# A change to a kernel

A Trainium2 kernel in Tile. Each change is traced through the code before it is run; then its result is given, and at the end why.

## The inputs

From the reference program:

~~~python
D_MODEL = 1024
BATCH = 1
SEQ = 256
DEPTH = 2
GRID_W = 64
CTX_LEN = 256
EPS = 1e-6
ROPE_BASE = 10000.0
N_MOD = 9
N_MOD_CTX_LAST = 5
N_BRANCH = 4
BRANCH_W = 512
FFN_HIDDEN = 2816
MLA_HEADS = 4
MLA_NOPE = 128
MLA_ROPE = 64
MLA_V = 128
MLA_Q_RANK = 256
MLA_KV_RANK = 256
MLA_BLOCK = 128
HY_W = 512
HY_EMB = 33
HY_FILT = 64
HY_SHORT = 3
HY_FAST_PCT = 0.3
HY_SLOW_PCT = 1.5
HY_TARGET = 1e-2
S5_W = 512
S5_H = 16
S5_G = S5_W // S5_H
S5_P = 64
NA_HEADS = 8
NA_DIM = 64
NA_WIN_R = 8
NA_WIN_C = 16
IN_SPLITS = (MLA_KV_RANK, MLA_ROPE, NA_HEADS * NA_DIM, NA_HEADS * NA_DIM, S5_W,
             MLA_Q_RANK, NA_HEADS * NA_DIM, 3 * HY_W, N_BRANCH * D_MODEL)
N_KV_SIDE = 5
N_IN = sum(IN_SPLITS)
N_CTX_COLS = sum(IN_SPLITS[:N_KV_SIDE])
kernel_name = 'hybrid_mla_hyena_s5_natten_block'
~~~

The reference program's inputs, by name, type and shape:

~~~text
x: float32 [1, 256, 1024]
c: float32 [1, 1024]
ctx: float32 [1, 256, 1024]
c_ctx: float32 [1024]
w_mod: float32 [2, 1024, 9216]
b_mod: float32 [2, 9216]
norm_g: float32 [2, 6, 1024]
ffn_w_in: float32 [2, 2, 1024, 5632]
ffn_w_out: float32 [2, 2, 2816, 1024]
w_in: float32 [2, 1024, 8256]
mla_g_q: float32 [2, 256]
mla_g_kv: float32 [2, 256]
mla_w_uq: float32 [2, 256, 4, 192]
mla_w_ukv: float32 [2, 256, 4, 256]
na_rpb: float32 [2, 8, 15, 31]
hy_conv_w: float32 [2, 3, 1536]
hy_conv_b: float32 [2, 1536]
hy_bias: float32 [2, 512]
hy_w1: float32 [2, 33, 64]
hy_b1: float32 [2, 64]
hy_freq1: float32 [2, 64]
hy_w2: float32 [2, 64, 64]
hy_b2: float32 [2, 64]
hy_freq2: float32 [2, 64]
hy_w3: float32 [2, 64, 1024]
s5_lam_re: float32 [2, 2, 32, 64]
s5_lam_im: float32 [2, 2, 32, 64]
s5_log_dt: float32 [2, 2, 32]
s5_b_re: float32 [2, 2, 32, 64, 16]
s5_b_im: float32 [2, 2, 32, 64, 16]
s5_c_re: float32 [2, 2, 32, 16, 64]
s5_c_im: float32 [2, 2, 32, 16, 64]
s5_d: float32 [2, 512]
s5_w_glu: float32 [2, 512, 1024]
s5_b_glu: float32 [2, 1024]
w_branch: float32 [2, 4, 512, 1024]
w_out: float32 [2, 1024, 1024]
~~~

## The kernel

This version passes the check below. Parts that the changes do not touch are left out, as marked.

~~~python
import math
from contextlib import ExitStack
import numpy as np
import concourse.bass as bass
import concourse.tile as tile
from concourse import mybir
from concourse.masks import make_identity
F32 = mybir.dt.float32
F32R = mybir.dt.float32r
BF16 = mybir.dt.bfloat16
AF = mybir.ActivationFunctionType
ALU = mybir.AluOpType
AX = mybir.AxisListType
P = 128
D = 1024
KT = 8
L = 2
NF = 22
NTOK = 512
EPS = 1e-6
EBASE = float(np.float32(np.e))
RMS_D = 32.0
Z_CKV, Z_KR, Z_NK, Z_U, Z_CQ, Z_NQ, Z_HY, Z_GATE = 0, 2, 3, 7, 11, 13, 17, 29
def _rope_swap():
    i = np.arange(64).reshape(2, 2, 16)
    return i[:, ::-1, :].reshape(64)
# ... lines 27 to 64 left out
NFIN = 6
RAW0 = 8
def layout(i):
# ... lines 68 to 78 left out
    def outw(w, nk):
        s = w.shape[:-2]
        ns = len(s)
        r = w.reshape(s + (nk, P, 2, 512))
        na = (nk - NFIN) // 2
        a = r[..., : 2 * na, :, :, :].reshape(s + (na, 2, P, 2, 512))
        pre = tuple(range(ns))
        a = a.transpose(pre + (ns + 3, ns, ns + 2, ns + 1, ns + 4))
        b = w.reshape(s + (nk, P, D))[..., nk - NFIN :, :, :]
        return a, b
# ... lines 89 to 91 left out
    cuts = np.cumsum([0, 256, 64, 512, 512, 512, 256, 512, 1536, 4096])
    part = lambda a: w[:, :, cuts[a] : cuts[a + 1]]
    kr = part(1)
    fm = np.concatenate(
# ... lines 96 to 115 left out
    def sp(a):
        return a.reshape(L, 2, 2, 8, 2, 64).transpose(4, 5, 0, 3, 1, 2).reshape(P, 64)
    dt = np.broadcast_to(i["s5_log_dt"][..., None], (L, 2, 32, 64))
    o["s5p"] = np.stack([sp(i["s5_lam_re"]), sp(i["s5_lam_im"]), sp(dt)], 1)
    def bp(a):
        return a.reshape(L, 2, 2, 8, 2, 64, 16).transpose(0, 3, 4, 5, 1, 2, 6)
    def cp(a):
        return a.reshape(L, 2, 2, 8, 2, 16, 64).transpose(0, 3, 4, 6, 1, 2, 5)
# ... lines 124 to 134 left out
def build(tc, A):
    nc = tc.nc
    V, S, G, T = nc.vector, nc.scalar, nc.gpsimd, nc.tensor
    st = ExitStack()
    PS = bass.MemoryType.PSUM
    def pool(stack, name, bufs=1, space=None, side=None):
        if space is None:
            return stack.enter_context(tc.tile_pool(name=name, bufs=bufs, side=side, reuse_waits="tile"))
        return stack.enter_context(tc.tile_pool(name=name, bufs=bufs, space=space))
    def dma(o, i):
        return nc.sync.dma_start(o, i)
    def after(*ins):
        stack = ExitStack()
        for i in ins:
            stack.enter_context(tc.issue_after(i.ins))
        return stack
    with st, tc.manual_schedule(engines={mybir.EngineType.PE}):
        cp = pool(st, "cp")
        hp = pool(st, "hp")
        wp = pool(st, "wp", 3)
        rp = pool(st, "rp", 4)
        sp = pool(st, "sp", 2)
        psa = pool(st, "psa", 4, PS)
        psy = pool(st, "psy", 4, PS)
        dp = pool(st, "dp", 1, bass.MemoryType.DRAM)
        ident = cp.tile([P, P], F32, name="ident")
        make_identity(nc, ident)
        mhalf = cp.tile([P, 4], F32, name="mhalf")
        V.memset(mhalf, -0.5)
        ones = cp.tile([P, 1], F32, name="ones")
        V.memset(ones, 1.0)
        xd = [dp.tile([P, D], F32, name=f"xd{t}") for t in range(4)]
        actd = [dp.tile([1, D], F32, name=f"actd{s}") for s in range(2)]
        def cmul(E, o_r, o_i, ar, ai, br, bi, tmp):
            E.tensor_tensor(o_r, ar, br, op=ALU.mult)
            E.tensor_tensor(tmp, ai, bi, op=ALU.mult)
            E.tensor_tensor(o_r, o_r, tmp, op=ALU.subtract)
            E.tensor_tensor(o_i, ar, bi, op=ALU.mult)
            E.tensor_tensor(tmp, ai, br, op=ALU.mult)
            E.tensor_tensor(o_i, o_i, tmp, op=ALU.add)
        def wchunk(src, shape, place=None):
            w = rp.tile(shape, F32, tag="raw", name="raw")
            dma(w, src)
            wh = place() if place else wp.tile(shape, F32R, tag="wh", name="wh")
            wl = place() if place else wp.tile(shape, F32R, tag="wl", name="wl")
            S.activation(wh, w, AF.Copy)
            V.tensor_tensor(wl, w, wh.bitcast(F32), op=ALU.subtract)
            return wh, wl
        def mm3(out, terms):
            n = len(terms)
            for i, (lh, ll, rh, rl) in enumerate(terms):
                T.matmul(out, lhsT=lh, rhs=rh, start=i == 0, stop=False)
                T.matmul(out, lhsT=lh, rhs=rl, start=False, stop=False)
                T.matmul(out, lhsT=ll, rhs=rh, start=False, stop=i == n - 1)
        def split(hi, lo, src, scale=1.0):
            S.activation(hi, src, AF.Copy, scale=scale)
            if scale == 1.0:
                V.tensor_tensor(lo, src, hi.bitcast(F32), op=ALU.subtract)
            else:
                V.scalar_tensor_tensor(lo, src, scale, hi.bitcast(F32), op0=ALU.mult, op1=ALU.subtract)
        mark = {}
        def rstd(ss0, ss1, n, w=1):
            v = sp.tile([P, 4], F32, tag="v", name="v", bufs=4)
            r = sp.tile([P, 4], F32, tag="r", name="r", bufs=4)
            if ss1 is None:
                V.tensor_scalar(v[:, :w], ss0, n * EPS, None, op0=ALU.add)
            else:
                V.scalar_tensor_tensor(v[:, :w], ss0, n * EPS, ss1, op0=ALU.add, op1=ALU.add)
            mark["pool"] = G.tensor_tensor(r[:, :w], v[:, :w], mhalf[:, :w], op=ALU.pow)
            return r
        md = [cp.tile([P, 2, 72], F32, name=f"md{l}") for l in range(L)]
        ngt = [cp.tile([P, 6, KT], F32, name=f"ng{l}") for l in range(L)]
        bmt = [cp.tile([P, 72], F32, name=f"bm{l}") for l in range(L)]
# ... lines 208 to 210 left out
        def mod_steps(l, js, act, raw=None):
            if callable(act):
                act = act()
            for j in js:
                ss = [1] if l == 1 and j >= 5 else [0, 1]
                for k in range(KT):
                    w = raw() if raw else rp.tile([P, D], F32, tag="raw", name="raw")
                    dma(w, A["wmod"][l, j, k])
                    c = j * KT + k
                    if 0 in ss or k % 2 == 0:
                        jk = sp.tile([P, D], BF16, tag="sq", name="jk", bufs=1)
                        V.scalar_tensor_tensor(
                            jk, w, 0.5, act[1], op0=ALU.mult, op1=ALU.mult, accum_out=md[l][:, 1, c : c + 1]
                        )
                    if 0 in ss or k % 2:
                        s = ss[0]
                        G.tensor_tensor(w, w, act[s], op=ALU.mult)
                        S.activation(w, w, AF.Copy, scale=0.5, accum_out=md[l][:, s, c : c + 1])
                    if k == KT - 1:
                        for s in ss:
                            m = md[l][:, s, j * KT : (j + 1) * KT]
                            V.tensor_tensor(m, m, bmt[l][:, j * KT : (j + 1) * KT], op=ALU.add)
                    yield
        def pre_coeff(l, base, gi, streams):
            a = cp.tile([P, 2, KT], F32, tag="pa", name="pa", bufs=2)
            for s in streams:
                V.scalar_tensor_tensor(
                    a[:, s], md[l][:, s, (base + 1) * KT : (base + 2) * KT], 1.0, ngt[l][:, gi], op0=ALU.add, op1=ALU.mult
                )
                V.tensor_scalar(a[:, s], a[:, s], RMS_D, None, op0=ALU.mult)
            return lambda s, k: (a[:, s, k : k + 1], md[l][:, s, base * KT + k : base * KT + k + 1])
        def gate_rows(l, base, gi, fac, streams):
            gr = cp.tile([P, 2, D], F32, tag="grow", name="grow", bufs=1)
            gc = cp.tile([P, 2, KT], F32, tag="gc", name="gc", bufs=2)
            for s in streams:
                V.scalar_tensor_tensor(
                    gc[:, s], md[l][:, s, (base + 2) * KT : (base + 3) * KT], fac * RMS_D, ngt[l][:, gi], op0=ALU.mult, op1=ALU.mult
                )
                for hf in range(2):
                    ps = psy.tile([P, 512], F32, tag="py", name="psg")
                    for j in range(4):
                        T.matmul(
                            ps[:, j * P : (j + 1) * P],
                            lhsT=gc[:, s, hf * 4 + j : hf * 4 + j + 1].to_broadcast([P, P]),
                            rhs=ident,
                            start=True,
                            stop=True,
                        )
                    S.activation(gr[:, s, hf * 512 : (hf + 1) * 512], ps, AF.Copy)
            return gr
        def new_h():
            hh = hp.tile([P, KT, NTOK], F32R, tag="hh", name="hh")
            hl = hp.tile([P, KT, NTOK], F32R, tag="hl", name="hl")
            return hh, hl
        def sumsq(ss, j, src):
            jk = sp.tile([P, D], BF16, tag="sq", name="sq", bufs=1)
            S.activation(jk[:, :512], src, AF.Square, accum_out=ss[:, j : j + 1])
        def norm_rows(xr, ss):
            r = rstd(ss[:, 0:1], ss[:, 1:2], D)
            xn = [sp.tile([P, 512], F32, tag="xn", name="xn", bufs=4) for _ in range(2)]
            V.tensor_scalar(xn[0], xr[:, :512], r[:, :1], None, op0=ALU.mult)
            S.activation(xn[1], xr[:, 512:], AF.Copy, scale=r[:, :1])
            return xn
        def norm_turn(xn):
            pts = [psa.tile([P, 512], F32, tag="pa", name="pt"), psy.tile([P, 512], F32, tag="py", name="pt")]
            for hf in range(2):
                for j in range(4):
                    T.transpose(pts[hf][:, j * P : (j + 1) * P], xn[hf][:, j * P : (j + 1) * P], ident)
            return pts
        def norm_cols(pts, t, coeff, h):
# ... lines 281 to 283 left out
            for hf in range(2):
                h3 = sp.tile([P, 4, P], F32, tag="h3", name="h3")
# ... lines 286 to 295 left out
                else:
                    mark["act"] = S.activation(hh[:, ks, c], h3, AF.Copy)
                mark["dve"] = V.tensor_tensor(hl[:, ks, c], h3, hh[:, ks, c].bitcast(F32), op=ALU.subtract)
        def boundary(m, ys, xr, nxt):
            s, gr = m // 2, nxt["gr"]
            ss = sp.tile([P, 2], F32, tag="ss2", name="ss2", bufs=4)
            tt = []
            for d in range(2):
                sumsq(ss, d, ys[d])
                tt.append(sp.tile([P, 512], F32, tag="t", name="tt"))
                V.tensor_tensor(tt[d], ys[d], gr[:, s, d * 512 : (d + 1) * 512], op=ALU.mult)
            r = rstd(ss[:, 0:1], ss[:, 1:2], D)
            s2 = sp.tile([P, 2], F32, tag="ss2", name="ss3", bufs=4)
            for d in range(2):
                dd = slice(d * 512, (d + 1) * 512)
                V.scalar_tensor_tensor(xr[:, dd], tt[d], r[:, :1], xr[:, dd], op0=ALU.mult, op1=ALU.add)
                if nxt["out"] is None:
                    sumsq(s2, d, xr[:, dd])
            if nxt["out"] is not None:
                dma(nxt["out"][m - 2], xr)
                return None
            xn = norm_rows(xr, s2)
            if m in nxt["keep"]:
                dma(xd[m], xr)
            def turn():
                norm_cols(norm_turn(xn), m, nxt["coeff"], nxt["h"])
            return turn
        def outproj(lhs, nk, wa, wb, toks, nxt, xpool2, place, step=lambda: None):
            na = (nk - NFIN) // 2
            ys = {}
            def om(m, d, kt, rh, rl):
                lh, ll = lhs(kt, m)
                o = ys[m][d]
                T.matmul(o, lhsT=lh, rhs=rh, start=kt == 0, stop=False)
                T.matmul(o, lhsT=lh, rhs=rl, start=False, stop=False)
                T.matmul(o, lhsT=ll, rhs=rh, start=False, stop=kt == nk - 1)
            for m in toks:
                ys[m] = [None, None]
            for d in range(2):
                for m in toks:
                    pl, tg = (psy, "py") if d == 0 else (psa, "pa")
                    ys[m][d] = pl.tile([P, 512], F32, tag=tg, name="y")
                for c in range(na):
# ... lines 339 to 343 left out
            W = [wchunk(wb[c], [P, D], place) for c in range(NFIN)]
            turns = []
            for i, m in enumerate(toks):
                xr = (xpool2() if i < 2 else xp).tile([P, D], F32, tag="xr", name="xr", bufs=2)
                dma(xr, nxt["src"][m])
                for d in range(2):
                    dd = slice(d * 512, (d + 1) * 512)
                    for c in range(NFIN):
                        om(m, d, nk - NFIN + c, W[c][0][:, dd], W[c][1][:, dd])
                    if i >= 2 and d == 0:
                        turns[i - 2]()
                turns.append(boundary(m, ys[m], xr, nxt))
            if nxt["out"] is not None:
                return []
            if len(toks) == 2:
# ... lines 359 to 362 left out
        LAT, CTX = slice(256, 512), slice(0, 256)
        def front(units, late):
            units[0](LAT)
            late[0]()
            units[1](LAT)
            late[1]()
            units[2](LAT)
            for u in units:
                u(CTX)
        def ffn(l, i, h, late, toks, nxt, gp, step, rows, fill):
            hh, hl = h
            g = []
            cs_all = slice(min(toks) * P, NTOK)
            def unit(f, ab):
                box = []
                def run(cs):
                    if not box:
                        box.append(wchunk(A["fin"][l, i, f, ab], [P, KT, P]))
                        box.append(psa.tile([P, 512], F32, tag="pa", name="pin"))
                    (wh, wl), ps = box
                    c = cs or cs_all
                    mm3(ps[:, c], [(wh[:, k], wl[:, k], hh[:, k, c], hl[:, k, c]) for k in range(KT)])
                    return ps
                return run
            def gate(f, ps):
                t = sp.tile([P, 512], F32, tag="t", name="t")
                S.activation(t[:, cs_all], ps[0][:, cs_all], AF.Tanh, scale=0.5)
                V.scalar_tensor_tensor(t[:, cs_all], t[:, cs_all], 1.0, ps[0][:, cs_all], op0=ALU.add, op1=ALU.mult)
                V.scalar_tensor_tensor(t[:, cs_all], t[:, cs_all], 0.5, ps[1][:, cs_all], op0=ALU.mult, op1=ALU.mult)
                gg = gp(f // 8).tile([P, 2, 512], F32R, tag="gg", name="gg", bufs=min(8, NF - f // 8 * 8))
                split(gg[:, 0, cs_all], gg[:, 1, cs_all], t[:, cs_all])
                g.append((gg[:, 0], gg[:, 1]))
            for f in range(NF):
                u = [unit(f, ab) for ab in range(2)]
                if late and f == 0:
                    u2 = [unit(1, ab) for ab in range(2)]
                    pss = []
                    def keep(v):
                        def run(cs):
                            ps = v(cs)
                            if cs is CTX:
                                pss.append(ps)
                                if len(pss) == 2:
                                    gate(0, pss)
                        return run
                    front([keep(u[0]), keep(u[1]), keep(u2[0])], late)
                elif late and f == 1:
                    gate(1, [pss[2], u2[1](None)])
                else:
                    gate(f, [v(None) for v in u])
                step()
                if f == NF - 3:
                    nxt["gr"] = rows()
            def lhs(kt, m):
                ms = slice(m * P, (m + 1) * P)
                return g[kt][0][:, ms], g[kt][1][:, ms]
            n_ = [0]
            def place():
                n_[0] += 1
                return gp((n_[0] - 1) // 8).tile([P, 2, 512], F32R, tag="gg", name="wf", bufs=8).rearrange("p a b -> p (a b)")
            fill()
            return outproj(lhs, NF, A["foa"][l, i], A["fob"][l, i], toks, nxt, lambda: gp(3), place, step)
        xp = pool(st, "xp", 2)
        xsrc = [A["ctx"][0], A["ctx"][1], A["x"][0], A["x"][1]]
        TALL = [2, 3, 0, 1]
        TLAT = [2, 3]
        def act_load():
            a = [xp.tile([P, D], F32, tag="xr", name="act") for _ in range(2)]
            for s in range(2):
                dma(a[s], actd[s].to_broadcast([P, D]))
            return a
        s5d = [dp.tile([P, 32, S5_TAB], F32, name=f"s5d{l}") for l in range(L)]
        Hd = [dp.tile([P, 4, 512], F32, name=f"Hd{l}") for l in range(L)]
        def stepper(gens, n, skip=0):
            todo = [g for g in gens]
            state = {"left": n, "count": sum(c for _, c in todo), "skip": skip}
            def step():
                if state["skip"]:
                    state["skip"] -= 1
                    return
                k = -(-state["count"] // max(state["left"], 1))
                state["left"] -= 1
                for _ in range(k):
                    while todo:
                        try:
                            next(todo[0][0])
                            state["count"] -= 1
                            break
                        except StopIteration:
                            todo.pop(0)
            return step
        class Gates:
            def __init__(self, stack, name, before=None):
                self.stack, self.name, self.before, self.pools = stack, name, before or {}, []
            def __call__(self, i):
                while len(self.pools) <= i:
                    n = len(self.pools)
                    if n in self.before:
                        self.before[n]()
                    self.pools.append(pool(self.stack, f"gp{self.name}{n}"))
                return self.pools[i]
        with ExitStack() as fs:
            with ExitStack() as s0:
                tp = pool(s0, "start")
                act = [tp.tile([P, D], F32, name=f"act{s}") for s in range(2)]
                acf = tp.tile([P, 2, KT], F32, name="acf")
                dma(acf, A["ccf"])
                acg = tp.tile([P, 2, KT], F32, name="acg")
                S.activation(acg, acf, AF.Tanh, scale=0.5)
                V.scalar_tensor_tensor(acf, acg, 1.0, acf, op0=ALU.add, op1=ALU.mult)
                for s in range(2):
                    for hf in range(2):
                        ps = psa.tile([P, 512], F32, tag="pa", name="psr")
# ... lines 476 to 486 left out
                for t in TALL:
                    xs0[t] = tp.tile([P, D], F32, name=f"x0_{t}")
                raw0 = lambda: tp.tile([P, D], F32, tag="raw0", name="raw0", bufs=RAW0)
                ms0 = mod_steps(0, [0], act, raw0)
                pm = [psy.tile([P, 512], F32, tag="py", name="pm1") for _ in range(2)]
                def rows0(t, load=True):
                    if load:
                        dma(xs0[t], xsrc[t])
                    ss = sp.tile([P, 2], F32, tag="ss2", name="ss2", bufs=4)
                    for d in range(2):
                        sumsq(ss, d, xs0[t][:, d * 512 : (d + 1) * 512])
                    xn0[t] = norm_rows(xs0[t], ss)
                for k in range(KT):
                    next(ms0)
                    w = raw0()
                    mark["sp"] = dma(w, A["wm1"][k])
                    for d in range(2):
                        T.matmul(
                            pm[d][0:2], lhsT=acf[:, :, k], rhs=w[:, d * 512 : (d + 1) * 512], start=k == 0, stop=k == KT - 1
                        )
                    if k in (1, 3):
                        rows0(TALL[k // 2])
                    if k in (5, 6):
                        pt0[TALL[k - 5]] = norm_turn(xn0[TALL[k - 5]])
                row = tp.tile([2, D], F32, name="mrow")
                for d in range(2):
                    S.activation(row[:, d * 512 : (d + 1) * 512], pm[d][0:2], AF.Copy, scale=0.5)
                pmt = psy.tile([P, 512], F32, tag="py", name="pmt")
# ... lines 515 to 521 left out
                for t in TLAT:
                    norm_cols(pt0[t], t, co, h)
                late = []
                with after(mark["sp"]):
                    for t in TALL[2:]:
                        dma(xs0[t], xsrc[t])
                for t in TALL[2:]:
                    with after(mark["act"], mark["dve"]):
                        rows0(t, False)
                    late.append(lambda t=t: norm_cols(norm_turn(xn0[t]), t, co, h))
            nxt = {}
            gp = Gates(fs, "A")
            gp(0)
            with ExitStack() as s1:
                tp5 = pool(s1, "s5s")
                with tc.high_priority(offset=-300), after(mark["sp"], mark["pool"], mark["dve"]):
                    setup_s5(tc, A, s5d, tp5, dma, cmul)
            gp(1)
            hs = ExitStack()
            hyp = hs.enter_context(tc.tile_pool(name="hym", bufs=1, reuse_waits="tile"))
            def close_hy():
                for _ in hyg:
                    pass
                hs.close()
            gp.before[2] = close_hy
            hyg = hyena_filters(tc, A, hyp, psy, Hd, dma)
            def fill0():
                nxt.update(src=xsrc, out=None, keep=TALL, coeff=pre_coeff(0, 3, 2, [0, 1]), h=new_h())
            acts = []
            def acts0():
                if not acts:
                    with after(mark["sp"]):
                        acts.extend(act_load())
                return acts
            st0 = stepper([(mod_steps(0, [2, 3, 4], acts0), 24), (mod_steps(0, [5, 6, 7, 8], acts0), 32)], 33, 3)
            def step0():
                st0()
                with after(mark["sp"], mark["dve"]):
                    next(hyg, None)
            late = ffn(0, 0, h, late, TALL, nxt, gp, step0, lambda: gate_rows(0, 0, 1, 0.5, [0, 1]), fill0)
            h = nxt["h"]
        E = dict(locals())
        for l in range(L):
            last = l == L - 1
            toks = TLAT if last else TALL
            streams = [1] if last else [0, 1]
            nx = dict(src=xd, out=None, keep=toks)
            late = mixer(E, l, h, late, toks, streams, nx)
            h = nx["h"]
            with ExitStack() as fs:
                gp = Gates(fs, f"B{l}")
                if last:
                    n3 = dict(src=xd, out=A["out"], keep=[])
                    ffn(l, 1, h, late, toks, n3, gp, lambda: None, lambda: gate_rows(l, 6, 5, 0.5, streams), lambda: None)
                else:
                    n3 = dict(src=xd, out=None, keep=TALL)
                    def fill1():
                        n3.update(coeff=pre_coeff(1, 0, 0, [0, 1]), h=new_h())
                    st1 = stepper([(mod_steps(1, [0, 1, 2, 3, 4], act_load), 40)], 32, 2)
                    late = ffn(l, 1, h, late, toks, n3, gp, st1, lambda: gate_rows(l, 6, 5, 0.5, streams), fill1)
                    h = n3["h"]
            if not last:
                with ExitStack() as fs:
                    gp = Gates(fs, "C")
                    n4 = dict(src=xd, out=None, keep=TLAT)
                    def fill2():
                        n4.update(coeff=pre_coeff(1, 3, 2, [0, 1]), h=new_h())
                    st2 = stepper([(mod_steps(1, [5, 6, 7, 8], act_load), 32)], 32, 2)
                    late = ffn(1, 0, h, late, TALL, n4, gp, st2, lambda: gate_rows(1, 0, 1, 0.5, [0, 1]), fill2)
                    h = n4["h"]
def sincos(V, sp, name, shape, ang, out_s, out_cm1):
    n = sp.tile(shape, F32, tag=name + "n", name="scn", bufs=1)
    q = sp.tile(shape, F32, tag=name + "q", name="scq", bufs=1)
    z = sp.tile(shape, F32, tag=name + "z", name="scz", bufs=1)
# ... lines 596 to 606 left out
    for _ in range(2):
# ... lines 608 to 611 left out
def reduce2pi(V, n, r, ang):
    magic = 12582912.0
    two_pi = 2.0 * math.pi
    c1 = 6.28125
    c2 = float(np.float32(np.round((two_pi - c1) * 2.0**20) / 2.0**20))
    c3 = float(np.float32(two_pi - c1 - c2))
    V.tensor_scalar(n, ang, float(np.float32(1.0 / two_pi)), magic, op0=ALU.mult, op1=ALU.add)
    V.tensor_scalar(n, n, -magic, None, op0=ALU.add)
    V.scalar_tensor_tensor(r, n, -c1, ang, op0=ALU.mult, op1=ALU.add)
    V.scalar_tensor_tensor(r, n, -c2, r, op0=ALU.mult, op1=ALU.add)
    V.scalar_tensor_tensor(r, n, -c3, r, op0=ALU.mult, op1=ALU.add)
def hyena_filters(tc, A, hp, psy, Hd, dma):
    nc = tc.nc
    V, S, T = nc.vector, nc.scalar, nc.tensor
    zft = hp.tile([33, 256], F32, name="zft")
    dma(zft, A["zft"])
    dft = hp.tile([P, 2, 2, 256], F32, name="dft0")
    dma(dft, A["dftf"])
    dec = hp.tile([P, 2, 512], F32, name="dec0")
    dma(dec, A["decay"])
    for l in range(L):
        hv = hp.tile([64, 4], F32, tag="hv", name="hv")
        dma(hv, A["hv"][l])
        w1 = hp.tile([33, 64], F32, tag="w1", name="w1")
        dma(w1, A["hw1"][l])
        w2 = hp.tile([64, 64], F32, tag="w2", name="w2")
        dma(w2, A["hw2"][l])
        w3 = hp.tile([64, D], F32, tag="w3", name="w3")
        dma(w3, A["hw3"][l])
        hyd = hp.tile([1, 512], F32, tag="hyd", name="hyd")
        dma(hyd, A["hyd"][l])
        if l == 0:
            yield
            yield
        cur = zft
        for i, w in enumerate((w1, w2)):
            ps = psy.tile([P, 512], F32, tag="py", name="psm")
            T.matmul(ps[:64, :256], lhsT=w, rhs=cur, start=True, stop=True)
            a = hp.tile([64, 256], F32, tag="a", name="a")
            n = hp.tile([64, 256], F32, tag="n", name="n")
# ... lines 652 to 656 left out
            cur = hp.tile([64, 256], F32, tag="cur", name="cur")
# ... lines 658 to 660 left out
        for nt in range(2):
            f12 = []
            for j in range(2):
                ps = psy.tile([P, 512], F32, tag="py", name="psm")
                T.matmul(ps, lhsT=cur[:, nt * P : (nt + 1) * P], rhs=w3[:, j * 512 : (j + 1) * 512], start=True, stop=True)
                f = hp.tile([P, 512], F32, tag="f12", name="f12", bufs=2)
                V.tensor_tensor(f, ps, dec[:, nt], op=ALU.mult)
                f12.append(f)
            su = hp.tile([P, 512], F32, tag="su", name="su", bufs=4)
# ... lines 670 to 672 left out
            df = hp.tile([P, 512], F32, tag="su", name="df", bufs=4)
# ... lines 674 to 676 left out
        for ri in range(2):
            for kt in range(2):
                ps = psy.tile([P, 512], F32, tag="py", name="psm")
# ... lines 680 to 683 left out
                H = hp.tile([P, 512], F32, tag="f12", name="H", bufs=2)
                S.activation(H, ps, AF.Copy)
                dma(Hd[l][:, ri * 2 + kt], H)
                yield
S5_TAB = 69
def s5_views(t):
    v = {"wr": t[:, :, 0:8], "wi": t[:, :, 8:16], "vr": t[:, :, 16:25], "vi": t[:, :, 25:34]}
    for i, k in enumerate(("p1r", "p1i", "p8r", "p8i")):
        v[k] = t[:, :, 34 + 8 * i : 42 + 8 * i]
    v.update(kr=t[:, :, 66], ki=t[:, :, 67], r8=t[:, :, 68])
    return v
def setup_s5(tc, A, s5d, tp, dma, cmul):
    nc = tc.nc
    V, S, G = nc.vector, nc.scalar, nc.gpsimd
    C = L * 32
    tab = tp.tile([P, C, S5_TAB], F32, name="s5tab")
    t5 = s5_views(tab)
    kr, ki, r8 = (t5[k] for k in ("kr", "ki", "r8"))
    pw = [tp.tile([P, C, 9], F32, name=f"s5pw{i}") for i in range(2)]
    tl = lambda n: tp.tile([P, C], F32, name="s5s_" + n)
    prm = tp.tile([P, 3, C], F32, name="s5s_prm")
# ... lines 705 to 740 left out
    def powers(tr, ti, zr, zi, n):
# ... lines 742 to 745 left out
        tmp = tp.tile([P, C, 4], F32, tag="s5pt", name="s5pt")
        cr, ci = zr, zi
        for w in (2, 4, 8):
            nr = tp.tile([P, C], F32, tag="s5nr", name="s5nr", bufs=2)
            ni = tp.tile([P, C], F32, tag="s5ni", name="s5ni", bufs=2)
            cmul(V, nr, ni, cr, ci, cr, ci, tmp[:, :, 0])
            cr, ci = nr, ni
            if w < 8:
                bc = lambda x: x.unsqueeze(2).to_broadcast([P, C, w])
                cmul(V, tr[:, :, w : 2 * w], ti[:, :, w : 2 * w], tr[:, :, :w], ti[:, :, :w], bc(cr), bc(ci), tmp[:, :, :w])
            elif n > 8:
# ... lines 757 to 769 left out
    def phases(key):
        for i, c in enumerate("ri"):
            f = pw[i].rearrange("p (a d e) k -> p d a e k", d=2, e=2)
            w = t5[key + c].rearrange("p (a d e) k -> p d a e k", d=2, e=2)
            for e in range(2):
                V.tensor_copy(w[:, 0, :, e], f[:, 0, :, e, 0:8])
                V.tensor_copy(w[:, 1, :, e], f[:, 1, :, e, 7::-1])
# ... lines 777 to 779 left out
    for _ in range(3):
        nr = tp.tile([P, C], F32, tag="s5nr", name="s5nr", bufs=2)
        ni = tp.tile([P, C], F32, tag="s5ni", name="s5ni", bufs=2)
# ... lines 783 to 797 left out
    def __init__(self, gen):
        self.gen, self.at, self.cond, self.done = gen, 0.0, None, False
class Loom:
    def __init__(self):
        self.now = 0.0
    def run(self, lanes, fill=()):
# ... lines 804 to 806 left out
        while not all(x.done for x in lanes):
            live = [x for x in every if not x.done and (x.cond is None or x.cond())]
            ready = [x for x in live if x.at <= self.now]
            x = ready[0] if ready else min(live, key=lambda y: y.at)
            self.now = max(self.now, x.at)
            try:
                r = next(x.gen)
            except StopIteration:
                x.done = True
# ... lines 816 to 818 left out
def mixer(E, l, h, late, toks, streams, nx):
    tc, A = E["tc"], E["A"]
    nc = tc.nc
    V, S, G, T = nc.vector, nc.scalar, nc.gpsimd, nc.tensor
    pool, dma = E["pool"], E["dma"]
    cp, sp, dp, psa, psy = E["cp"], E["sp"], E["dp"], E["psa"], E["psy"]
    wchunk, mm3, split, rstd, cmul = E["wchunk"], E["mm3"], E["split"], E["rstd"], E["cmul"]
    ident, ones, mhalf = E["ident"], E["ones"], E["mhalf"]
    hh, hl = h
    lo = min(toks) * P
    NA = slice(lo, NTOK)
    FULL = slice(0, NTOK)
    nf = 1.0 if lo == 0 else 0.5
    UNIT = 5120.0
    loom = Loom()
    def pa():
        return psa.tile([P, 512], F32, tag="pa", name="pm")
    def py():
        return psy.tile([P, 512], F32, tag="py", name="pn")
    def zunit(ti, full=False):
        box = []
        def run(cs=None):
            if not box:
                box.append(wchunk(A["winf"][l, ti], [P, KT, P]))
                box.append(pa())
            W, ps = box
            c = cs or (FULL if full else NA)
            mm3(ps[:, c], [(W[0][:, k], W[1][:, k], hh[:, k, c], hl[:, k, c]) for k in range(KT)])
            return ps
        return run
    def zfm(ti, full=False):
        return zunit(ti, full)()
    def fine(o, terms, cs):
        n = len(terms)
        for i, (lh, ll, rh, rl) in enumerate(terms):
            T.matmul(o, lhsT=lh, rhs=rh, start=i == 0, stop=False)
            T.matmul(o, lhsT=lh, rhs=rl, start=False, stop=False)
            T.matmul(o, lhsT=ll, rhs=rh, start=False, stop=i == n - 1)
            if i % 2 == 1 and i < n - 1:
                yield UNIT / 4 * (1.0 if cs.stop - cs.start == NTOK else 0.5), 0
    def zfine(ti, cs):
        W = wchunk(A["winf"][l, ti], [P, KT, P])
        ps = pa()
        yield from fine(ps[:, cs], [(W[0][:, k], W[1][:, k], hh[:, k, cs], hl[:, k, cs]) for k in range(KT)], cs)
        return ps
    ms = ExitStack()
    with ms:
        mp = pool(ms, f"mp{l}")
        acc = [None] * KT
        done = set()
        def brt():
            return (
                mp.tile([P, NTOK], F32R, tag="brh", name="brh", bufs=8),
                mp.tile([P, NTOK], F32R, tag="brl", name="brl", bufs=8),
            )
        early = []
        def gates_early(n):
            for j in range(KT):
                ps = yield from zfine(Z_GATE + n * 8 + j, NA)
                tg = acc[j][:, 0:lo]
                S.activation(tg, ps[:, NA], AF.Tanh, scale=0.5)
                early.append(tg)
                yield UNIT / 4 * nf, 0
        def merge(n, br):
            for jp in range(4):
                tgs = []
                for jj in range(2):
# ... lines 886 to 889 left out
                    tg = mp.tile([P, NTOK], F32, tag="tg", name="tg", bufs=2)
# ... lines 891 to 894 left out
                for jj in range(2):
                    j, tg = jp * 2 + jj, tgs[jj]
                    pp = pa()
                    js = slice(jj * P, (jj + 1) * P)
                    yield from fine(
                        pp[:, NA], [(wb[0][:, k, js], wb[1][:, k, js], br[k][0][:, NA], br[k][1][:, NA]) for k in range(4)], NA
                    )
                    if acc[j] is None:
                        acc[j] = mp.tile([P, NTOK], F32, tag="acc", name="acc", bufs=KT)
# ... lines 904 to 912 left out
        ud = dp.tile([P, 32, 64], F32, name=f"ud{l}")
        def fill_lane():
            udv = ud.rearrange("(s h) g c -> g h s c", h=16)
            for q in range(4):
                ps = yield from zfine(Z_U + q, FULL)
                u = sp.tile([P, 8, 64], F32, tag="t", name="u")
# ... lines 919 to 925 left out
            for n, k in ((0, "a"), (3, "d"), (1, "b")):
                yield 0, 0, lambda: k in br
                yield from merge(n, br[k])
                done.add(k)
# ... lines 930 to 933 left out
        def softmax(ps, nk, pool_, tag):
            nm = sp.tile([P, 1], F32, tag="nm", name="nm", bufs=4)
            V.tensor_reduce(nm, ps[:, :nk], AX.X, ALU.max, negate=True)
            pr = pool_.tile([P, NTOK], F32, tag=tag, name="pr", bufs=2)
            sm = sp.tile([P, 1], F32, tag="sm", name="sm", bufs=4)
            S.activation(pr[:, :nk], ps[:, :nk], AF.Exp, bias=nm, accum_out=sm)
            rs = sp.tile([P, 1], F32, tag="rs", name="rs", bufs=4)
            V.reciprocal(rs, sm)
            V.tensor_scalar(pr[:, :nk], pr[:, :nk], rs, None, op0=ALU.mult)
            return pr
        def turned(pr, nk, pool_):
            pt = py()
            for k in range(nk // P):
                T.transpose(pt[:, k * P : (k + 1) * P], pr[:, k * P : (k + 1) * P], ident)
            ptS = pool_.tile([P, NTOK], F32, tag="pts", name="pts", bufs=2)
            S.activation(ptS[:, :nk], pt[:, :nk], AF.Copy)
            return ptS
        with ExitStack() as as_:
            ap = pool(as_, f"ap{l}")
            rope = ap.tile([P, 256], F32, name="rope")
            dma(rope, A["rope"])
            gq = ap.tile([P, 2], F32, name="gq")
            dma(gq, A["gq"][l])
            V.tensor_scalar(gq, gq, 16.0, None, op0=ALU.mult)
            gkv = ap.tile([P, 2], F32, name="gkv")
            dma(gkv, A["gkv"][l])
            V.tensor_scalar(gkv, gkv, 16.0, None, op0=ALU.mult)
            mask = ap.tile([P, 256], F32, name="mask")
            dma(mask, A["mask"])
            mscale = float(192.0**-0.5)
            def rope_evac(out, ps, b, cs, scale):
                rows = slice(b, b + 64)
                if cs.start == 0:
                    S.activation(out[rows, 0:256], ps[0:64, 0:256], AF.Copy, scale=scale)
                tmp = sp.tile([P, 512], F32, tag="t", name="rt")[:, :256]
                V.scalar_tensor_tensor(out[rows, 256:512], ps[0:64, 256:512], scale, rope[0:64], op0=ALU.mult, op1=ALU.mult)
                V.scalar_tensor_tensor(tmp[rows], ps[64:128, 256:512], scale, rope[64:128], op0=ALU.mult, op1=ALU.mult)
                V.tensor_tensor(out[rows, 256:512], out[rows, 256:512], tmp[rows], op=ALU.add)
            def squares(pss, cs):
                ck, sqs = [], []
                for ps in pss:
                    c = ap.tile([P, NTOK], F32, tag="ck", name="ck", bufs=2)
                    S.activation(c[:, cs], ps[:, cs], AF.Copy)
                    q = sp.tile([P, NTOK], F32, tag="h3", name="t")
                    S.activation(q[:, cs], ps[:, cs], AF.Square)
                    ck.append(c)
                    sqs.append(q)
                return ck, sqs
            def sums(sqs, t0):
                pss = py()
                for t in range(t0, 4):
                    for i in range(2):
                        T.matmul(pss[:, t : t + 1], lhsT=sqs[i][:, t * P : (t + 1) * P], rhs=ones, start=i == 0, stop=i == 1)
                sv = sp.tile([P, 4], F32, tag="sv", name="sv")
                S.activation(sv[:, t0:4], pss[:, t0:4], AF.Copy)
                return rstd(sv[:, t0:4], None, 256, 4 - t0)
# ... lines 990 to 1007 left out
            krT = ap.tile([P, NTOK], F32, name="krT")
            first = []
            def keep(v):
                def run(cs):
                    ps = v(cs)
                    if cs is E["CTX"]:
                        first.append(ps)
                        if len(first) == 2:
                            first.extend(squares(first, FULL))
                        if len(first) == 5:
                            rope_evac(krT, ps, 0, FULL, 1.0)
                return run
            E["front"]([keep(zunit(Z_CKV)), keep(zunit(Z_CKV + 1)), keep(zunit(Z_KR))], late)
            S.activation(krT[64:128], krT[0:64], AF.Copy)
            def mla():
# ... lines 1023 to 1035 left out
                for hp_ in range(2):
# ... lines 1037 to 1039 left out
                    for hq in range(2):
                        ps = pa()
                        mm3(ps, [(wkv[0][:, k, hq, 0:128], wkv[1][:, k, hq, 0:128], ckvn[k][0], ckvn[k][1]) for k in range(2)])
                        kn.append(ap.tile([P, NTOK], F32, tag="kn", name="kn", bufs=2))
                        S.activation(kn[hq], ps, AF.Copy)
                        yield UNIT / 4, 0
                    qr = ap.tile([P, NTOK], F32, tag="qr", name="qr", bufs=1)
                    for hq in range(2):
                        for part in range(2):
# ... lines 1049 to 1054 left out
                            if part == 0:
                                qn.append(ap.tile([P, NTOK], F32, tag="qn", name="qn", bufs=2))
# ... lines 1057 to 1060 left out
                    vt = ap.tile([P, 4, 256], F32, tag="vt", name="vt", bufs=1)
# ... lines 1062 to 1110 left out
            nvt = [ap.tile([P, NTOK], F32, tag="nv", name="nv", bufs=4) for _ in range(4)]
            nqk = {}
            nstart = [0]
            def na_proj():
                for hf in range(2):
                    pv = [pa(), pa()]
                    W = [wchunk(A["winv"][l, hf, c], [P, 4, 256]) for c in range(2)]
# ... lines 1118 to 1132 left out
                for hp_ in range(4):
                    yield 0, 0, lambda: nstart[0] >= hp_ - 1
                    ps = yield from zfine(Z_NK + hp_, FULL)
                    nk_ = ap.tile([P, NTOK], F32, tag="nk", name="nk", bufs=2)
# ... lines 1137 to 1139 left out
                    nq_ = ap.tile([P, NTOK], F32, tag="nq", name="nq", bufs=2)
# ... lines 1141 to 1143 left out
            def na_jobs():
                out = []
                yield 0, 0, lambda: "a" in br
                for hp_ in range(4):
                    bt = ap.tile([P, 2, 2, 256], F32, tag="bt", name="bt", bufs=1)
# ... lines 1149 to 1194 left out
        with ExitStack() as hs:
            yp = pool(hs, f"yp{l}")
            dftf = yp.tile([P, 2, 2, 256], F32, name="dftf")
            dma(dftf, A["dftf"])
            dfti = yp.tile([P, 2, 2, 256], F32, name="dfti")
            dma(dfti, A["dfti"])
            cw = yp.tile([P, 12, 3], F32, name="cw")
            dma(cw, A["cw"][l])
            cb = yp.tile([P, 12], F32, name="cb")
            dma(cb, A["cb"][l])
            Ht = yp.tile([P, 4, 512], F32, name="Ht")
            dma(Ht, E["Hd"][l])
            Hs = [[Ht[:, ri * 2 + kt] for kt in range(2)] for ri in range(2)]
            def conv(ch, out):
                ps = zfm(Z_HY + ch)
                S.activation(out[:, NA], ps[:, NA], AF.Identity, scale=cw[:, ch, 1:2], bias=cb[:, ch : ch + 1])
                ns = 2 if lo == 0 else 1
                o3 = out[:, NA].rearrange("p (s n) -> p s n", s=ns)
                p3 = ps[:, NA].rearrange("p (s n) -> p s n", s=ns)
                V.scalar_tensor_tensor(
                    o3[:, :, 1:256], p3[:, :, 0:255], cw[:, ch, 0:1], o3[:, :, 1:256], op0=ALU.mult, op1=ALU.add
                )
                V.scalar_tensor_tensor(
                    o3[:, :, 0:255], p3[:, :, 1:256], cw[:, ch, 2:3], o3[:, :, 0:255], op0=ALU.mult, op1=ALU.add
                )
            sT = yp.tile([P, 4, 512], F32, name="sT")
            x0 = []
            def hy_in():
                t0 = lo // P
                def turn(i, v):
                    ps = py()
                    for t in sorted(toks):
                        T.transpose(ps[:, t * P : (t + 1) * P], v[:, t * P : (t + 1) * P], ident)
                    S.activation(
                        sT[:, t0:4, i * P : (i + 1) * P], ps[:, NA].rearrange("p (t c) -> p t c", c=P), AF.Copy
                    )
                prev = None
                for i in range(4):
                    v = sp.tile([P, NTOK], F32, tag="t", name="t")
                    conv(i, v)
                    yield UNIT * nf, 0
                    x1 = sp.tile([P, NTOK], F32, tag="h3", name="pr")
# ... lines 1237 to 1242 left out
                c = yp.tile([P, NTOK], F32, tag="x0", name="x0", bufs=4)
# ... lines 1244 to 1248 left out
            def hy_x0():
                for i in range(1, 4):
                    c = yp.tile([P, NTOK], F32, tag="x0", name="x0", bufs=4)
                    conv(8 + i, c)
                    x0.append(c)
                    yield UNIT * nf, 0
            def hy_out():
                yield 0, 700
                out = [None] * 4
                for s in streams:
                    Y = {}
                    for kt in range(2):
# ... lines 1261 to 1268 left out
                        yr = yp.tile([P, 512], F32, tag="Y", name="Y", bufs=4)
                        yi = yp.tile([P, 512], F32, tag="Y", name="Y", bufs=4)
                        tm = sp.tile([P, NTOK], F32, tag="t", name="t")
# ... lines 1272 to 1274 left out
                        tm = sp.tile([P, NTOK], F32, tag="t", name="t")
# ... lines 1276 to 1308 left out
        for _ in fill.gen:
            pass
        for _ in merge(2, br["c"]):
# ... lines 1312 to 1314 left out
        mh, ml = (mo.tile([P, KT, NTOK], F32R, name=n) for n in ("mh", "ml"))
# ... lines 1316 to 1319 left out
        def lhs(kt, m):
            s_ = slice(m * P, (m + 1) * P)
            return mh[:, kt, s_], ml[:, kt, s_]
        ms.close()
        with os_ as xs:
            xq = []
            def place():
                return xpool2().tile([P, D], F32R, tag="wf", name="wf", bufs=2 * NFIN)
            def xpool2():
                if not xq:
                    xq.append(pool(xs, f"mx{l}"))
                return xq[0]
            return E["outproj"](lhs, KT, A["woa"][l], A["wob"][l], toks, nx, xpool2, place)
def s5_lane(E, l, lo, ud, pa, py, brt, vp, br, done):
    tc, A, dp, dma, cmul = E["tc"], E["A"], E["dp"], E["dma"], E["cmul"]
    sp, ident, wchunk, mm3, split = E["sp"], E["ident"], E["wchunk"], E["mm3"], E["split"]
    nc = tc.nc
    V, S, G, T = nc.vector, nc.scalar, nc.gpsimd, nc.tensor
    NA = slice(lo, NTOK)
# ... lines 1339 to 1341 left out
    d5 = vp.tile([P, L, 8], F32, name="d5")
    dma(d5, A["s5d"])
    eye = vp.tile([P, 16], F32, name="eye16")
    dma(eye, A["eye16"])
    bgh = vp.tile([P, 8], F32, name="bgh")
# ... lines 1347 to 1351 left out
    X = {}
    def prep(sl):
        s5t = vp.tile([P, 4, S5_TAB], F32, tag="s5t", name="s5t", bufs=2)
        dma(s5t, E["s5d"][l][:, sl * 4 : sl * 4 + 4])
        s5 = s5_views(s5t)
        prm = vp.tile([P, 4, 4, 16], F32, tag="prm", name="prm", bufs=2)
        dma(prm, A["s5bc"][l, sl].rearrange("p a (x h) -> p a x h", h=16))
        ut = vp.tile([P, 2, 2, 64], F32, tag="ut", name="ut", bufs=2)
        dma(ut, udr[:, :, sl * 2 : sl * 2 + 2])
        tmp = vp.tile([P, 4, 9, 16], F32, tag="tmp", name="tmp", bufs=1)
        bbt = vp.tile([P, 144], F32, tag="bb", name="bb", bufs=2)
# ... lines 1363 to 1366 left out
        wt = vp.tile([P, 2, 4, 8, 16], F32, tag="wt", name="wt", bufs=1)
        vv = vp.tile([P, 2, 4, 9, 16], F32, tag="vv", name="vv", bufs=2)
# ... lines 1369 to 1376 left out
        rot = vp.tile([P, 2, 4, 8, 8], F32, tag="rot", name="rot", bufs=2)
# ... lines 1378 to 1381 left out
        dec = vp.tile([P, 2, 2, 2, 64], F32, tag="dec", name="dec5", bufs=1)
# ... lines 1383 to 1388 left out
    def prep2(sl):
        x_ = X[sl]
        s5, wt, bb = x_["s5"], x_["wt"], x_["bbv"]
        tv = sp.tile([P, 512], F32, tag="t", name="t")
        cmul(
            V, wt[:, 0], wt[:, 1], bk(s5["wr"], 8), bk(s5["wi"], 8), bh(bb[:, 0], 8), bh(bb[:, 1], 8),
            tv.rearrange("p (x s h) -> p x s h", s=8, h=16),
        )
    def inner(sl):
# ... lines 1398 to 1413 left out
        strip = vp.tile([P, 240], F32, tag="strip", name="strip", bufs=1)
# ... lines 1415 to 1420 left out
        sd = dp.tile([4, 32, 240], F32, tag="sd", name="sd", bufs=2)
        dma(sd.rearrange("q h d -> (q h) d"), strip)
        tz = vp.tile([P, 4, P], F32, tag="tz", name="tz", bufs=2)
# ... lines 1424 to 1426 left out
    def weights(sl):
        W = vp.tile([P, 2, 4, P], F32, tag="W", name="W", bufs=1)
        for ri in range(2):
            ps = py()
            for x in range(4):
                T.transpose(ps[:, x * P : (x + 1) * P], X[sl]["wt"][:, ri, x], ident)
            S.activation(W[:, ri], ps, AF.Copy)
        X[sl]["W"] = W
    def states(sl):
# ... lines 1436 to 1438 left out
        at = lambda ri, x: (x // 2) * 256 + ri * 128 + (x % 2) * 64
# ... lines 1440 to 1452 left out
        xq = vp.tile([P, 512], F32, tag="xq", name="xq", bufs=1)
        tv = sp.tile([P, 512], F32, tag="t", name="t")
# ... lines 1455 to 1458 left out
        sc = vp.tile([P, 528], F32, tag="sc", name="sc", bufs=1)[:, :512]
# ... lines 1460 to 1462 left out
        spv = vp.tile([P, 528], F32, tag="sc", name="spv", bufs=1).rearrange("p (d r e c) -> p d r e c", d=2, r=2, e=2)
# ... lines 1464 to 1518 left out
    for sl in range(8):
        if sl % 4 == 0:
            yc = vp.tile([P, 8, P], F32, tag="yc", name="yc", bufs=1)
# ... lines 1522 to 1536 left out
        if sl % 4 == 3:
# ... lines 1538 to 1542 left out
            for b in range(8 // nt):
# ... lines 1544 to 1546 left out
                a = sp.tile([P, NTOK], F32, tag="h3", name="pr")
# ... lines 1548 to 1559 left out
    for j in range(4):
        W = wchunk(A["wglu"][l, j], [P, 4, 2, P])
# ... lines 1562 to 1573 left out
        t = sp.tile([P, NTOK], F32, tag="t", name="t")
        S.activation(t[:, NA], pg[1][:, NA], AF.Tanh, scale=0.5, bias=bgh[:, 4 + j : 5 + j])
        u = sp.tile([P, NTOK], F32, tag="h3", name="pr")
# ... lines 1577 to 1583 left out
UNIT_GLU = 5120.0
def kernel(**inputs):
# ... lines 1586 to 1589 left out
    A = {}
    for name, a in arrays.items():
        A[name] = nc.dram_tensor(name, a.shape, mybir.dt.from_np(a.dtype), kind="ExternalInput").ap()
    A["out"] = nc.dram_tensor("out", (2, P, D), F32, kind="ExternalOutput").ap()
# ... lines 1594 to 1598 left out
~~~

## The check

Each version is built for the chip and then run in the instruction-level simulator with its race detector on. The run must end, and the outputs must be finite and agree with the reference within bounds. A version can fail by a data race, a semaphore race, a deadlock, NaN or inf, wrong values, a read of memory that it has not written, or a refusal by the build. The simulator fills memory that was never written with NaN and refuses most reads of bytes that still belong to an earlier tile. Tile gives a tile its slot at its first write; tiles of one tag take their slots in the order in which the code first writes them, while other ready work may be reordered; a deadlock over slots is found when the kernel is built.

## Change 1, to the kernel above

~~~diff
--- before.py
+++ after.py
@@ -63,7 +63,8 @@
     c["eye16"] = e.reshape(P, 16)
     return c
 NFIN = 6
-RAW0 = 8
+RAW0 = 7
+HYS = (1, 2, 2, 2, 2, 3, 3, 2)
 def layout(i):
     i = {k: np.asarray(v) for k, v in i.items()}
     o = {}
@@ -496,8 +497,12 @@
                     for d in range(2):
                         sumsq(ss, d, xs0[t][:, d * 512 : (d + 1) * 512])
                     xn0[t] = norm_rows(xs0[t], ss)
+                hyp = pool(s0, "hym")
+                hyg = hyena_filters(tc, A, hyp, psa, Hd, dma)
                 for k in range(KT):
                     next(ms0)
+                    for _ in range(HYS[k]):
+                        next(hyg, None)
                     w = raw0()
                     mark["sp"] = dma(w, A["wm1"][k])
                     for d in range(2):
@@ -508,6 +513,8 @@
                         rows0(TALL[k // 2])
                     if k in (5, 6):
                         pt0[TALL[k - 5]] = norm_turn(xn0[TALL[k - 5]])
+                for _ in hyg:
+                    pass
                 row = tp.tile([2, D], F32, name="mrow")
                 for d in range(2):
                     S.activation(row[:, d * 512 : (d + 1) * 512], pm[d][0:2], AF.Copy, scale=0.5)
@@ -532,19 +539,11 @@
             nxt = {}
             gp = Gates(fs, "A")
             gp(0)
+            gp(1)
             with ExitStack() as s1:
                 tp5 = pool(s1, "s5s")
                 with tc.high_priority(offset=-300), after(mark["sp"], mark["pool"], mark["dve"]):
                     setup_s5(tc, A, s5d, tp5, dma, cmul)
-            gp(1)
-            hs = ExitStack()
-            hyp = hs.enter_context(tc.tile_pool(name="hym", bufs=1, reuse_waits="tile"))
-            def close_hy():
-                for _ in hyg:
-                    pass
-                hs.close()
-            gp.before[2] = close_hy
-            hyg = hyena_filters(tc, A, hyp, psy, Hd, dma)
             def fill0():
                 nxt.update(src=xsrc, out=None, keep=TALL, coeff=pre_coeff(0, 3, 2, [0, 1]), h=new_h())
             acts = []
@@ -554,11 +553,7 @@
                         acts.extend(act_load())
                 return acts
             st0 = stepper([(mod_steps(0, [2, 3, 4], acts0), 24), (mod_steps(0, [5, 6, 7, 8], acts0), 32)], 33, 3)
-            def step0():
-                st0()
-                with after(mark["sp"], mark["dve"]):
-                    next(hyg, None)
-            late = ffn(0, 0, h, late, TALL, nxt, gp, step0, lambda: gate_rows(0, 0, 1, 0.5, [0, 1]), fill0)
+            late = ffn(0, 0, h, late, TALL, nxt, gp, st0, lambda: gate_rows(0, 0, 1, 0.5, [0, 1]), fill0)
             h = nxt["h"]
         E = dict(locals())
         for l in range(L):
@@ -620,7 +615,7 @@
     V.scalar_tensor_tensor(r, n, -c1, ang, op0=ALU.mult, op1=ALU.add)
     V.scalar_tensor_tensor(r, n, -c2, r, op0=ALU.mult, op1=ALU.add)
     V.scalar_tensor_tensor(r, n, -c3, r, op0=ALU.mult, op1=ALU.add)
-def hyena_filters(tc, A, hp, psy, Hd, dma):
+def hyena_filters(tc, A, hp, psa, Hd, dma):
     nc = tc.nc
     V, S, T = nc.vector, nc.scalar, nc.tensor
     zft = hp.tile([33, 256], F32, name="zft")
@@ -642,10 +637,9 @@
         dma(hyd, A["hyd"][l])
         if l == 0:
             yield
-            yield
         cur = zft
         for i, w in enumerate((w1, w2)):
-            ps = psy.tile([P, 512], F32, tag="py", name="psm")
+            ps = psa.tile([P, 512], F32, tag="pa", name="psm")
             T.matmul(ps[:64, :256], lhsT=w, rhs=cur, start=True, stop=True)
             a = hp.tile([64, 256], F32, tag="a", name="a")
             n = hp.tile([64, 256], F32, tag="n", name="n")
@@ -661,7 +655,7 @@
         for nt in range(2):
             f12 = []
             for j in range(2):
-                ps = psy.tile([P, 512], F32, tag="py", name="psm")
+                ps = psa.tile([P, 512], F32, tag="pa", name="psm")
                 T.matmul(ps, lhsT=cur[:, nt * P : (nt + 1) * P], rhs=w3[:, j * 512 : (j + 1) * 512], start=True, stop=True)
                 f = hp.tile([P, 512], F32, tag="f12", name="f12", bufs=2)
                 V.tensor_tensor(f, ps, dec[:, nt], op=ALU.mult)
@@ -676,7 +670,7 @@
             yield
         for ri in range(2):
             for kt in range(2):
-                ps = psy.tile([P, 512], F32, tag="py", name="psm")
+                ps = psa.tile([P, 512], F32, tag="pa", name="psm")
                 for nt in range(2):
                     T.matmul(
                         ps, lhsT=dft[:, ri, nt, kt * P : (kt + 1) * P], rhs=fsd[nt][ri], start=nt == 0, stop=nt == 1
~~~

### Trace

1. The diff, in order.
 - `RAW0` goes from 8 to 7 (slots of tag `raw0`), and `HYS = (1, 2, 2, 2, 2, 3, 3, 2)` is new.
 - In the start block, `hyp = pool(s0, "hym")` and `hyg` are created before the `KT` loop. Each trip advances `hyg` by `HYS[k]`, and a drain follows the loop.
 - `gp(1)` moves ahead of the `s5s` pool; `hs`, `close_hy` and `gp.before[2]` go.
 - `step0` goes; `st0` is passed to `ffn`. The `after(mark["sp"], mark["dve"])` around the filter steps goes too.
 - `hyena_filters` takes `psa`; its three `psm` allocations use tag `pa`; one of two initial `yield`s goes.

2. Names and order of definition. `Hd`, `psa`, `dma`, `A` and `tc` exist before the start block: `Hd` is made before `stepper`. `HYS` is module-level and has 8 entries for `KT = 8`. After the change no printed line uses `psy` inside `hyena_filters`, `close_hy` or the removed `hs` of `build`. `Gates` copes with an empty `before`. `st0` takes no argument and is called as `step()` in `ffn` and `outproj`. `E = dict(locals())` still holds every key that the printed mixer lines read. This closes.

3. Does the generator finish before its pool closes? `HYS` sums to 17. The printed yields are one at `l == 0`, and per layer one at the end of each of two `nt` trips and one per (`ri`, `kt`), four. Line 660 is left out; a yield per MLP layer would give 1 + 2·8 = 17. Whatever that count is, `next(hyg, None)` is harmless when exhausted, and `for _ in hyg: pass` runs inside `s0`. So every filter instruction is traced while `hym` is open.

4. PSUM slots. Tags `pa` and `py` have 4 slots each, 2 KiB per tile, so 8 banks. `pm` holds two `py` slots through the loop. At k = 5 and 6, `norm_turn` takes one `pa` and one `py` each, held until `norm_cols(pt0[t], ...)` after the loop. `py` is then at 2 + 2 = 4, full. Filters on `py` there would have had nothing free; the change uses `pa`.
 In `pa`, the `psr` tiles of the row computation come first; their later lines are among those left out, and `act` is built from them before the loop. At k = 5 two or more slots remain, and after k = 6 exactly two remain: 4 − 2. A filter tile is written by one matmul (or a two-matmul group for the transform) and read by one evacuation such as `V.tensor_tensor(f, ps, dec[:, nt], op=ALU.mult)` or `S.activation(H, ps, AF.Copy)`; it needs nothing of `pt0` to be released. Two circulating slots suffice.

5. Can PE's fixed order make a cycle? PE follows the written order through `manual_schedule`. In trip k come the filter matmuls, then the two `wm1` matmuls, then for k = 5, 6 the transposes. First trip: `HYS[0] = 1` reaches only the DMAs up to the first yield. Middle trip k = 5: three filter steps need `cur`, `w3`, `dec`, and Vector/Scalar work on `hym` tiles. None of that reads `pm`, `mrow` or `co`. Last trip k = 7: two steps plus the drain, then `row` reads `pm`.
 `pmt` is the fifth live `py` request. It comes after `row` evacuates `pm`, whose last matmul is behind the last in-loop filter steps in PE order. The drain adds nothing that depends on `pmt`. There is no back edge.

6. The accumulating group `pm` stays open while filter matmuls run. Could a `start=True` of a filter clear its bits? The Trainium skill's PSUM page says `first_mm` clears the bits of the whole 2 KiB bank on the written quadrants. Each PSUM tile is padded to a bank, and `pm` lives in `psy` while filters live in `psa`, so the banks differ. Closed.

7. `raw0` with seven slots. Each trip takes two tiles: one `wmod`, one `wm1`, 16 in all. Tile 7 waits until some earlier tile's readers are done; tile 0's are the `scalar_tensor_tensor`, the in-place Pool multiply and the `S.activation`. Those need `act` and `md`, both ready. Tile 1's readers are the two `wm1` matmuls of trip 0, which precede on PE. Tile 15 is trip 7's `w`, waiting for a slot that some earlier tile has released. All waits point backwards.

8. `hym` reuse across layers: `hv`, `w1`, `w2`, `w3`, `hyd` have one slot; layer 1's DMA waits for layer 0's reads. `su` with four slots holds two per `nt`, used by the transform matmuls; layer 1's first `su` waits for those, earlier on PE. `f12` and `H` share two slots, with `f12` consumed by `su`/`df` before `H`. These loops keep their order from before.

9. Space in the start block, per partition.
 Base: `cp` about 11.1 KiB (`grow` 8), `hp` 32, `wp` 24, `rp` 16, `sp` about 18, `xp` 8: 109 KiB.
 `start`: `act` 8, `xs0` 16, `raw0` 28, `row` 4, small 0.1: 56 KiB. `hym`: 1 + 4 + 4 + 0.5 + 4 + 2 + 3 + 4 + 8 = 30.5 KiB.
 Sum about 196 against about 208. Lines 476–486 and 515–521 may add tiles, so the total cannot be completed.

10. Space with `gp(0)`, `gp(1)` and `s5s`: 109 + 64 leaves about 35 KiB. `s5s` has `tab` 64·69·4 = 17,664 bytes, `pw` 4,608, `prm` 768, `s5pt` 1,024, `s5nr`/`s5ni` 1,024: 25,088 bytes, plus 256-byte `tl` tiles and `sincos` scratch left out. About 10 KiB, some forty such tiles, would be needed to overflow. Closed as far as printed.

11. Pool nesting and address reuse. `hym` is opened after `start` in `s0` and closes first. `s1` closes before `gp(2)` is opened at f = 16, so the stack order holds. `late` closures read `xn0`, which sits in `sp`, not in the closed `start`. `gp(1)` and `s5s` now lie over the old `start`/`hym` bytes; `reuse_waits="tile"` keeps waits on those tiles. `gp(2)` waits for `s5s` work, which needs no FFN result in printed lines.

12. Removed ordering. `after(...)` only added same-engine edges for queueing; data dependencies on `Hd` remain. `dma(Hd[l][:, ri * 2 + kt], H)` still precedes the mixer's `dma(Ht, E["Hd"][l])`, and both name the same DRAM tile, so the dependency is tracked. All 4 blocks of each layer are written by the drain.

13. Weighing. Numerics and operands are unchanged. The riskiest access is the filter's `pa` tile while two `pt0` tiles sit in `psa`; two free slots and immediate evacuation close it. The remaining doubt is space in steps 9 and 10, where lines are left out. The forecast is a pass.

Verdict before the run: it passes the check (chance of passing: 79 in 100).

### Result

The version passed the check.

## Why change 1 passed

A near version deadlocked:

~~~text
DeadlockException: Deadlock detected!
Tile wh_1044 (needed by I-1046, InstActivation from kernel.py::181) is waiting for a slot of tag 'wh' (without tag= or offset=, a tile's tag is its name) of pool 'wp' (bufs=3); all of that tag's slots are held by wh_824, wh_879, wh_934.
Tile raw_1180 (needed by I-1181, InstDMACopy from kernel.py::146) is waiting for a slot of tag 'raw' (without tag= or offset=, a tile's tag is its name) of pool 'rp' (bufs=4); all of that tag's slots are held by raw_1042, raw_1080, raw_1111, raw_1149.
[cut]
~~~

From that version to this one:

~~~diff
--- before.py
+++ after.py
@@ -499,5 +499,5 @@
                     xn0[t] = norm_rows(xs0[t], ss)
                 hyp = pool(s0, "hym")
-                hyg = hyena_filters(tc, A, hyp, psy, Hd, dma)
+                hyg = hyena_filters(tc, A, hyp, psa, Hd, dma)
                 for k in range(KT):
                     next(ms0)
@@ -616,5 +616,5 @@
     V.scalar_tensor_tensor(r, n, -c2, r, op0=ALU.mult, op1=ALU.add)
     V.scalar_tensor_tensor(r, n, -c3, r, op0=ALU.mult, op1=ALU.add)
-def hyena_filters(tc, A, hp, psy, Hd, dma):
+def hyena_filters(tc, A, hp, psa, Hd, dma):
     nc = tc.nc
     V, S, T = nc.vector, nc.scalar, nc.tensor
@@ -640,5 +640,5 @@
         cur = zft
         for i, w in enumerate((w1, w2)):
-            ps = psy.tile([P, 512], F32, tag="py", name="psm")
+            ps = psa.tile([P, 512], F32, tag="pa", name="psm")
             T.matmul(ps[:64, :256], lhsT=w, rhs=cur, start=True, stop=True)
             a = hp.tile([64, 256], F32, tag="a", name="a")
@@ -656,5 +656,5 @@
             f12 = []
             for j in range(2):
-                ps = psy.tile([P, 512], F32, tag="py", name="psm")
+                ps = psa.tile([P, 512], F32, tag="pa", name="psm")
                 T.matmul(ps, lhsT=cur[:, nt * P : (nt + 1) * P], rhs=w3[:, j * 512 : (j + 1) * 512], start=True, stop=True)
                 f = hp.tile([P, 512], F32, tag="f12", name="f12", bufs=2)
@@ -671,5 +671,5 @@
         for ri in range(2):
             for kt in range(2):
-                ps = psy.tile([P, 512], F32, tag="py", name="psm")
+                ps = psa.tile([P, 512], F32, tag="pa", name="psm")
                 for nt in range(2):
                     T.matmul(
~~~

The tightest place is the last trip of the `KT` loop, k = 7. By then tag `py` of `psy`, with 4 slots, is full. `pm` holds two, open until `stop=k == KT - 1`. `norm_turn` at k = 5 and k = 6 holds one each, kept until `norm_cols(pt0[t], t, co, h)` after the loop.

Trip 7 writes its filter matmuls ahead of its two `wm1` matmuls, and `manual_schedule` keeps PE in written order. A `psm` tile of tag `py` would therefore wait for a slot that is freed only after PE work queued behind it. The line that keeps it right is `ps = psa.tile([P, 512], F32, tag="pa", name="psm")`: the two turned tokens hold only two of four `pa` slots, and each filter tile is read out without needing `pm` or `pt0`.

The near version differs only in that pool and tag, and it deadlocked. Its printed lines name `wh_1044` and `raw_1180`, waiting on `wp` and `rp`. These are likely downstream: weight slots held for matmuls that a stalled PE never issues. The `py` pair itself is not printed. The rule comes from the code: slot counts plus PE's written order. The build found the cycle, so the near version never became a program.

On a chip. No chip run of this version is shown, and a pass in the simulator leaves that open.

The trace in hindsight. The forecast was right. Step 4 decided it: it counted `py` as full after k = 6, noted that filters there would find nothing free, and left two `pa` slots circulating. Step 5 added the PE order that makes this matter. The `HYS` sum of 17, the 16 `raw0` tiles, about 196 KiB in the start block and 25,088 bytes for `s5s` all recount. Steps 3, 4, 5, 8, 9 and 10 rested partly on left-out lines: the yields of the two-layer network, the `psr` tiles, the readers of `su`, and further tiles. The result settles the open space doubt of steps 9 and 10, since the build accepted the kernel.

To carry over. When matmul work is moved into a loop whose accumulators stay open, count that PSUM tag's slots at the last trip, and check in PE's written order whether whatever frees a slot comes after the matmul that needs it.
